# A change to a kernel

A Trainium2 kernel in raw Bass for eight cores. Each change is traced through the code before it is run; then its result is given, and at the end why.

## The reference

~~~python
import math
import jax
import jax.numpy as jnp
from jax import lax
import numpy as np
D_MODEL = 1024
BATCH = 16
SEQ = 2048
DEPTH = 1
DEC_BATCH = 4
DEC_SEQ = 4096
PAST_LEN = 128
D_FF = 2816
CHUNK = 128
A_WIDTH = 512
A_GROUPS = 8
A_GROUP_DIM = A_WIDTH // A_GROUPS
B_HEADS = 4
HEAD_DIM = 64
B_QK = B_HEADS * 2 * HEAD_DIM
B_V = B_HEADS * 2 * HEAD_DIM
Q_BLOCK = 128
N_BUCKETS = 32
MAX_DISTANCE = 128
IN_COLS = 2 * A_WIDTH + 2 * B_QK + B_V + 2 * D_MODEL
EPS = 1e-6
kernel_name = "hybrid_sgu_diffattn_macaron_encoder"
def rms_norm(x, g):
    xf = x.astype(jnp.float32)
    y = xf * lax.rsqrt(jnp.mean(xf * xf, axis=-1, keepdims=True) + EPS)
    return (y * g.astype(jnp.float32)).astype(x.dtype)
def swiglu_ffn(x, w_in, w_out):
    gate, up = jnp.split(x @ w_in, 2, axis=-1)
    return (jax.nn.silu(gate) * up) @ w_out
def rel_position_bucket(rel):
    half = N_BUCKETS // 2
    max_exact = half // 2
    bucket = jnp.where(rel > 0, half, 0).astype(jnp.int32)
    n = jnp.abs(rel)
    nf = jnp.maximum(n, 1).astype(jnp.float32)
    large = max_exact + (jnp.log(nf / max_exact) / math.log(MAX_DISTANCE / max_exact)
                         * (half - max_exact)).astype(jnp.int32)
    large = jnp.minimum(large, half - 1)
    return bucket + jnp.where(n < max_exact, n, large)
def spatial_gating(u, v, norm_g, w_s, b_s):
    B, S, _ = v.shape
    vc = rms_norm(v, norm_g).reshape(B, S // CHUNK, CHUNK, A_GROUPS, A_GROUP_DIM)
    s = jnp.einsum('gts,bcsgd->bctgd', w_s, vc) + b_s.T[None, None, :, :, None]
    return u * s.reshape(B, S, A_WIDTH)
def diff_attention(q, k, v, lam, rel_bias):
    B, S, H, _, dh = q.shape
    nq = S // Q_BLOCK
    qb = jnp.moveaxis(q.reshape(B, nq, Q_BLOCK, H, 2, dh), 1, 0)
    kpos = jnp.arange(S, dtype=jnp.int32)
    def one_block(args):
        qblk, start = args
        logits = jnp.einsum('bqhcd,bkhcd->bhcqk', qblk, k,
                            preferred_element_type=jnp.float32)
        qpos = start + jnp.arange(Q_BLOCK, dtype=jnp.int32)
        bias = rel_bias[rel_position_bucket(kpos[None, :] - qpos[:, None])].astype(jnp.float32)
        logits = logits + jnp.transpose(bias, (2, 0, 1))[None, :, None]
        p = jax.nn.softmax(logits, axis=-1)
        w = p[:, :, 0] - lam * p[:, :, 1]
        return jnp.einsum('bhqk,bkhe->bqhe', w.astype(v.dtype), v)
    starts = jnp.arange(nq, dtype=jnp.int32) * Q_BLOCK
    out = lax.map(one_block, (qb, starts))
    return jnp.moveaxis(out, 0, 1).reshape(B, S, H, 2 * dh)
def encoder_layer(x, layer_idx, rel_bias, ffn1_norm, ffn1_w_in, ffn1_w_out, mix_norm, w_in,
                  gate_bias, sgu_norm, sgu_w, sgu_b, q_norm, k_norm, lambda_q1, lambda_k1,
                  lambda_q2, lambda_k2, diff_subln, w_proj_a, w_proj_b, w_out,
                  ffn2_norm, ffn2_w_in, ffn2_w_out, final_norm):
    B, S, _ = x.shape
    x = x + 0.5 * swiglu_ffn(rms_norm(x, ffn1_norm), ffn1_w_in, ffn1_w_out)
    h = rms_norm(x, mix_norm)
    proj = h @ w_in
    c0 = 2 * A_WIDTH
    c1 = c0 + B_QK
    c2 = c1 + B_QK
    c3 = c2 + B_V
    uv, q, k, v, g = jnp.split(proj, [c0, c1, c2, c3], axis=-1)
    u, va = jnp.split(jax.nn.gelu(uv), 2, axis=-1)
    a_out = spatial_gating(u, va, sgu_norm, sgu_w, sgu_b)
    q = rms_norm(q.reshape(B, S, B_HEADS, 2, HEAD_DIM), q_norm) * (HEAD_DIM ** -0.5)
    k = rms_norm(k.reshape(B, S, B_HEADS, 2, HEAD_DIM), k_norm)
    v = v.reshape(B, S, B_HEADS, 2 * HEAD_DIM)
    lambda_init = 0.8 - 0.6 * math.exp(-0.3 * layer_idx)
    lam = (jnp.exp(jnp.sum(lambda_q1.astype(jnp.float32) * lambda_k1.astype(jnp.float32)))
           - jnp.exp(jnp.sum(lambda_q2.astype(jnp.float32) * lambda_k2.astype(jnp.float32)))
           + lambda_init)
    b_out = diff_attention(q, k, v, lam, rel_bias)
    b_out = (rms_norm(b_out, diff_subln) * (1.0 - lambda_init)).reshape(B, S, B_V)
    gates = jax.nn.sigmoid((g + gate_bias).astype(jnp.float32)).astype(x.dtype)
    g_a, g_b = jnp.split(gates, 2, axis=-1)
    merged = g_a * (a_out @ w_proj_a) + g_b * (b_out @ w_proj_b)
    x = x + merged @ w_out
    x = x + 0.5 * swiglu_ffn(rms_norm(x, ffn2_norm), ffn2_w_in, ffn2_w_out)
    return rms_norm(x, final_norm)
def setup_inputs(seed: int = 0) -> dict:
    key = jax.random.key(seed)
    ks = iter(jax.random.split(key, 40))
    nrm = lambda shape, s: jax.random.normal(next(ks), shape, jnp.float32) * s
    gain = lambda shape: 1.0 + nrm(shape, 0.01)
    L = DEPTH
    return {
        "x_prompt": nrm((BATCH, SEQ, D_MODEL), 1.0),
        "x_sample": nrm((DEC_BATCH, DEC_SEQ, D_MODEL), 1.0),
        "rel_bias": nrm((N_BUCKETS, B_HEADS), 0.5),
        "ffn1_norm": gain((L, D_MODEL)),
        "ffn1_w_in": nrm((L, D_MODEL, 2 * D_FF), D_MODEL ** -0.5),
        "ffn1_w_out": nrm((L, D_FF, D_MODEL), D_FF ** -0.5),
        "mix_norm": gain((L, D_MODEL)),
        "w_in": nrm((L, D_MODEL, IN_COLS), D_MODEL ** -0.5),
        "gate_bias": nrm((L, 2 * D_MODEL), 0.02),
        "sgu_norm": gain((L, A_WIDTH)),
        "sgu_w": nrm((L, A_GROUPS, CHUNK, CHUNK), CHUNK ** -0.5),
        "sgu_b": 1.0 + nrm((L, A_GROUPS, CHUNK), 0.02),
        "q_norm": gain((L, HEAD_DIM)),
        "k_norm": gain((L, HEAD_DIM)),
        "lambda_q1": nrm((L, HEAD_DIM), 0.1),
        "lambda_k1": nrm((L, HEAD_DIM), 0.1),
        "lambda_q2": nrm((L, HEAD_DIM), 0.1),
        "lambda_k2": nrm((L, HEAD_DIM), 0.1),
        "diff_subln": gain((L, 2 * HEAD_DIM)),
        "w_proj_a": nrm((L, A_WIDTH, D_MODEL), A_WIDTH ** -0.5),
        "w_proj_b": nrm((L, B_V, D_MODEL), B_V ** -0.5),
        "w_out": nrm((L, D_MODEL, D_MODEL), D_MODEL ** -0.5),
        "ffn2_norm": gain((L, D_MODEL)),
        "ffn2_w_in": nrm((L, D_MODEL, 2 * D_FF), D_MODEL ** -0.5),
        "ffn2_w_out": nrm((L, D_FF, D_MODEL), D_FF ** -0.5),
        "final_norm": gain((L, D_MODEL)),
    }
def reference(x_prompt, x_sample, rel_bias, ffn1_norm, ffn1_w_in, ffn1_w_out, mix_norm, w_in,
              gate_bias, sgu_norm, sgu_w, sgu_b, q_norm, k_norm, lambda_q1, lambda_k1,
              lambda_q2, lambda_k2, diff_subln, w_proj_a, w_proj_b, w_out,
              ffn2_norm, ffn2_w_in, ffn2_w_out, final_norm):
    y_prompt = x_prompt
    y_sample = x_sample
    for l in range(DEPTH):
        layer_params = (ffn1_norm[l], ffn1_w_in[l], ffn1_w_out[l], mix_norm[l], w_in[l],
                        gate_bias[l], sgu_norm[l], sgu_w[l], sgu_b[l], q_norm[l], k_norm[l],
                        lambda_q1[l], lambda_k1[l], lambda_q2[l], lambda_k2[l], diff_subln[l],
                        w_proj_a[l], w_proj_b[l], w_out[l], ffn2_norm[l], ffn2_w_in[l],
                        ffn2_w_out[l], final_norm[l])
        y_prompt = encoder_layer(y_prompt, l, rel_bias, *layer_params)
        y_sample = encoder_layer(y_sample, l, rel_bias, *layer_params)
    return (y_prompt, y_sample)
~~~

## The kernel

This version passes the check below. Parts that the changes do not touch are left out, as marked.

~~~python
import math
import numpy as np
import concourse.bass as bass
import concourse.mybir as mybir
from concourse.bass_utils import run_bass_kernel_spmd
from contextlib import ExitStack
F32 = mybir.dt.float32
BF16 = mybir.dt.bfloat16
AF = mybir.ActivationFunctionType
ALU = mybir.AluOpType
AX = mybir.AxisListType
D = 1024
DFF = 2816
EPS = 1e-6
GELU_A = math.sqrt(0.044715)
GELU_C = math.sqrt(2.0 / math.pi)
LAMBDA_INIT = 0.8 - 0.6 * math.exp(0.0)
NTOK = 6144
ARENA_BYTES = 210944
MASK = -30000.0
class Op:
    __slots__ = ("eng", "fn", "deps", "is_dma", "ch", "ch_idx", "signaled", "tick")
    def __init__(self, eng, fn, is_dma=False, ch=None):
        self.eng = eng
        self.fn = fn
        self.deps = []
        self.is_dma = is_dma
        self.ch = ch
        self.ch_idx = 0
        self.signaled = False
        self.tick = 0
class Prog:
    ENGS = ["pe", "act", "dve", "pool", "sp"]
    def __init__(self, nc):
        self.nc = nc
        self.ops = {e: [] for e in self.ENGS}
        self.last_w = {}
        self.readers = {}
        self.ch_ops = {}
        self.extent = {}
        self.alias = {}
        self.touched = {}
    def place(self, name, lo, hi):
        assert name not in self.extent, name
        self.alias[name] = []
        for other, (a, b) in self.extent.items():
            if a < hi and lo < b:
                self.alias[name].append(other)
                self.alias[other].append(name)
        self.extent[name] = (lo, hi)
    def add(self, eng, fn, reads=(), writes=(), dma_ch=None):
# ... lines 52 to 97 left out
    def emit(self, stack):
        nc = self.nc
        esem = {}
        for e in self.ENGS:
            if e == "sp":
                continue
            esem[e] = stack.enter_context(nc.semaphore("S_" + e))
        chsem = {}
        for i, ch in enumerate(self.ch_ops):
            chsem[ch] = stack.enter_context(nc.semaphore("D%d" % i))
# ... lines 108 to 142 left out
        def _(eng):
            run("pe", eng)
        @block.scalar
        def _(eng):
            run("act", eng)
        @block.vector
        def _(eng):
            run("dve", eng)
        @block.gpsimd
        def _(eng):
            run("pool", eng)
        @block.sync
        def _(eng):
            run("sp", eng)
class Ring:
    def __init__(self, bufs, seq, fill):
        self.seq = seq
        self.fill = fill
        self.loaded = 0
        self.used = 0
        self.where = []
        for i in bufs:
            self._issue(i)
    def _issue(self, buf):
        if self.loaded < len(self.seq):
            self.fill(buf, self.seq[self.loaded])
            self.where.append(buf)
            self.loaded += 1
    def get(self, piece):
        assert self.seq[self.used] == piece, (self.seq[self.used], piece)
        buf = self.where[self.used]
        self.used += 1
        return buf
    def release(self, buf):
        self._issue(buf)
class Recorder:
    def __init__(self):
        self.seq = []
    def get(self, piece):
        self.seq.append(piece)
        return 0
    def release(self, buf):
        pass
class Task:
    __slots__ = ("w", "fn", "deps", "at")
    def __init__(self, w, fn, deps):
        self.w = w
        self.fn = fn
        self.deps = list(deps)
        self.at = None
    def ready(self, now):
        return all(d.at is not None and (lag is None or d.at + lag <= now) for d, lag in self.deps)
class Clock:
    def __init__(self):
        self.now = 0.0
class Filler:
    def __init__(self, tasks, steps, clock, step_us, least_us):
        self.tasks = list(tasks)
        self.total = sum(t.w for t in tasks)
        self.steps = steps
        self.done = 0.0
        self.clock = clock
        self.step_us = step_us
        self.least_us = least_us
# ... lines 207 to 246 left out
def build_program():
    nc = bass.Bass("TRN2", target_bir_lowering=False)
    st = ExitStack()
    H = {}
# ... lines 251 to 259 left out
    ]:
        H[name] = nc.dram_tensor(name, list(shape), F32, kind="ExternalInput")
    y = nc.dram_tensor("y", [NTOK, D], F32, kind="ExternalOutput")
    x1d = nc.dram_tensor("x1d", [NTOK, D], F32)
    x2d = nc.dram_tensor("x2d", [NTOK, D], F32)
    hTd = nc.dram_tensor("hTd", [12, 128, 4096], BF16)
    gscr = nc.dram_tensor("gscr", [4, 128, 512], F32)
    wscr = nc.dram_tensor("wscr", [37, 128, 4096], BF16)
    def bc(h, n, off=0):
        return bass.AP(h, off, [[0, 128], [1, n]])
    with st:
        P = Prog(nc)
        arena = st.enter_context(nc.sbuf_tensor("arena", [128, ARENA_BYTES // 2], BF16))
        PS = [st.enter_context(nc.psum_tensor("ps%d" % i, [128, 1024], F32)) for i in range(4)]
        class Alloc:
            def __init__(self, base, limit=ARENA_BYTES):
                self.off = base
                self.limit = limit
            def __call__(self, name, dtype, shape):
# ... lines 279 to 288 left out
                if dtype == F32:
                    a = a.bitcast(F32)
                if len(shape) == 2:
                    a = a.rearrange("p (a b) -> p a b", a=shape[0])
                elif len(shape) == 3:
                    a = a.rearrange("p (a b c) -> p a b c", a=shape[0], b=shape[1])
                return a
        dry = [False]
        def A(*args, **kw):
            if not dry[0]:
                P.add(*args, **kw)
        def psbank(i):
            return PS[i // 2][:, (i % 2) * 512:(i % 2) * 512 + 512]
        def psbank_bf(i):
            return psbank(i).bitcast(BF16)
# ... lines 304 to 309 left out
        gk = fx("gk", F32, [1])
        gbias = fx("gbias", F32, [16])
        bsT = fx("bsT", F32, [8])
        wsT = fx("wsT", BF16, [8, 128])
        nlam = fx("nlam", F32, [1])
        cpos = fx("cpos", F32, [4])
        cneg = fx("cneg", F32, [4])
        cposm = fx("cposm", F32, [4])
        cnegm = fx("cnegm", F32, [4])
        parc = fx("parc", F32, [1])
        mhalf = fx("mhalf", F32, [8])
        strips = {}
        for side in ("neg", "pos"):
            for part in ("hi", "lo"):
                strips[(side, part)] = fx("strip_" + side + part, BF16, [4, 384])
        f_ss = fx("f_ss", F32, [8])
        f_rs = fx("f_rs", F32, [8])
        RBASE = fx.off
        TBASE = 96544
        fv = Alloc(RBASE)
        wout = fv("wout", BF16, [22, D])
        f_xb = [fv("f_xb%d" % i, F32, [D]) for i in range(3)]
        f_xn = [fv("f_xn%d" % i, BF16, [D]) for i in range(2)]
        xnT = [fv("xnT0", BF16, [8, 1024])]
        fwin = [fv("fwin%d" % i, BF16, [4096]) for i in range(2)]
        f_junk = fv("f_junk", BF16, [D])
        assert fv.off <= RBASE + TBASE
        fv.off = RBASE + TBASE
        xnT.append(fv("xnT1", BF16, [8, 1024]))
        fwin.append(fv("fwin2", BF16, [4096]))
        f_sg = [fv("f_sg%d" % i, F32, [512]) for i in range(2)]
        actT_lo = fv("actTlo", BF16, [11, 1024])
        late_off = fv.off
        actT_hi = fv("actThi", BF16, [11, 1024])
        f_xr = [fv("f_xr%d" % i, F32, [D]) for i in range(3)]
        hst_off = fv.off
        hst = fv("hst", BF16, [8, 512])
        gfin = Alloc(hst_off)("gfin", F32, [D])
        def act_of(slot):
            return (actT_lo, actT_hi)[slot // 11][:, slot % 11, :]
        def act_name(slot):
            return ("actTlo", "actThi")[slot // 11]
        tv = Alloc(RBASE)
        KT = tv("KT", BF16, [4, 4096])
        V = tv("V", BF16, [32, 4, 129])
        wvb_off = tv.off
        QT = [tv("QT%d" % i, BF16, [4, 512]) for i in range(2)]
        wvb = Alloc(wvb_off)("wvb", BF16, [4096])
        QS = [tv("QS%d" % i, BF16, [4, 512]) for i in range(2)]
        PT = [tv("PT%d" % i, BF16, [1024]) for i in range(3)]
        o_sb = tv("o_sb", F32, [2, 4, 129])
        t_o = tv("t_o", F32, [4, 128])
        t_osq = tv("t_osq", F32, [4, 128])
        assert tv.off == RBASE + TBASE
        thT = [tv("thT%d" % i, BF16, [8, 512]) for i in range(2)]
        wp = [tv("wp0", BF16, [4096])]
        hb0_off = tv.off
        obn = tv("obn", BF16, [4, 512])
        boT = tv("boT", BF16, [4, 512])
        assert tv.off == hb0_off + 8192
        hb0 = Alloc(hb0_off)("hb0", BF16, [8, 512])
        AT = [tv("AT%d" % i, BF16, [4, 512]) for i in range(3)]
        wp += [tv("wp%d" % i, BF16, [4096]) for i in range(1, 3)]
        t_r8 = tv("t_r8", F32, [8])
        t_os = tv("t_os", F32, [8])
        late_pre = tv.off
        t_xg = [tv("t_xg%d" % i, F32, [D]) for i in range(2)]
        t_sw = tv("t_sw", F32, [D])
        t_vn = tv("t_vn", BF16, [512])
        t_s1 = tv("t_s1", F32, [512])
        t_A = [tv("t_A%d" % i, BF16, [512]) for i in range(2)]
        t_vs = tv("t_vs", F32, [4])
        t_k8 = [tv("t_k8%d" % i, F32, [8]) for i in range(4)]
        early_pre = tv.off
        t_raw = [tv("t_raw%d" % i, F32, [512]) for i in range(3)]
        t_sq = [tv("t_sq%d" % i, F32, [512]) for i in range(2)]
        t_qn = [tv("t_qn%d" % i, BF16, [512]) for i in range(2)]
        t_qs = [tv("t_qs%d" % i, BF16, [512]) for i in range(2)]
        pv = Alloc(late_pre)
        t_xh = [pv("t_xh%d" % i, F32, [D]) for i in range(2)]
        pv = Alloc(early_pre)
        t_ta = [pv("t_ta%d" % i, F32, [512]) for i in range(2)]
        t_tb = [pv("t_tb%d" % i, F32, [512]) for i in range(2)]
        mT = pv("mT", BF16, [8, 512])
        tmp = Alloc(late_off)
        s_rb = tmp("s_rb", F32, [4])
        s_rbB = tmp("s_rbB", F32, [4, 128])
        s_oh = tmp("s_oh", F32, [512])
# ... lines 398 to 409 left out
        def load_gcol(i, nm):
            A("sp", lambda e: e.dma_start(
                out=gcol[:, i, :], in_=H[nm].ap().rearrange("o (k p) -> p (o k)", p=128),
                allow_slow_non_contiguous=True), writes=[("gcol", i)], dma_ch=("gcol", i))
        load_gcol(0, "ffn1_norm")
        conv = []
        def conv_dma(piece, dst, src):
            i = len(conv)
            def go():
                A("pool", lambda e: e.dma_start(out=dst, in_=src), writes=[("wscr", piece, i)], dma_ch=("cv", i % 6))
                conv_of.setdefault(piece, []).append(("wscr", piece, i))
            conv.append(go)
        conv_of = {}
        Q_P, U_P, VA_P, WK_P, WV_P, OC_P, WO_P = 22, 23, 24, 25, 26, 27, 35
        def conv_ffn(h, base):
            win = h.ap().rearrange("(k p) c -> p k c", p=128)
            for pc in range(11):
                d = wscr.ap()[base + pc].rearrange("p (k c) -> p k c", k=8)
                conv_dma(base + pc, d[:, :, 0:256], win[:, :, pc * 256:(pc + 1) * 256])
                conv_dma(base + pc, d[:, :, 256:512], win[:, :, DFF + pc * 256:DFF + (pc + 1) * 256])
# ... lines 430 to 451 left out
        def convert(n):
            for _ in range(n):
                if conv_next[0] < len(conv):
                    conv[conv_next[0]]()
                    conv_next[0] += 1
        def wload(bufs, nm):
            def fill(i, piece):
                n = 3072 if OC_P <= piece < WO_P else 4096
                A("sp", lambda e: e.dma_start(out=bufs[i][:, 0:n], in_=wscr.ap()[piece][:, 0:n]), reads=list(conv_of[piece]),
                  writes=[nm + str(i)], dma_ch=(nm, i))
            return fill
        nblk = [0]
        def rows(t, b):
            return t.ap()[b * 128:(b + 1) * 128, :]
        def rms_of(src, src_res, n, scale, junk, junk_res, ss, rs, key):
            A("dve", lambda e: e.memset(ss, 0.0), writes=[key])
            A("act", lambda e: e.activation(out=junk, in_=src, func=AF.Square, scale=scale, accum_out=ss),
              reads=[src_res, key], writes=[key, junk_res])
            A("pool", lambda e: e.tensor_scalar(out=ss, in0=ss, scalar1=EPS, scalar2=None, op0=ALU.add),
              reads=[key], writes=[key])
            A("pool", lambda e: e.tensor_tensor(out=rs, in0=ss, in1=mhalf[:, 0:1], op=ALU.pow),
              reads=[key, "mhalf"], writes=[key])
# ... lines 474 to 480 left out
            def scale():
                xn = f_xn[i % 2]
                A("act", lambda e: e.mul(out=xn, in_=src, mul=rs), reads=[src_res, key], writes=["f_xn%d" % (i % 2)])
# ... lines 484 to 488 left out
        def norm_b(i, gi, dst, dst_res):
            xn = f_xn[i % 2]
            bank = 6 + (i % 2)
            for k in range(8):
                A("pe", lambda e, k=k: e.transpose(out=psbank_bf(bank)[:, k * 128:(k + 1) * 128],
                                                   in_=xn[:, k * 128:(k + 1) * 128], identity=idb),
                  reads=["f_xn%d" % (i % 2), "idb"], writes=[("ps", bank)])
            A("dve", lambda e: e.tensor_tensor(
                out=dst, in0=psbank_bf(bank).rearrange("p (k t) -> p k t", k=8),
                in1=gcol[:, gi, :].unsqueeze(2).to_broadcast([128, 8, 128]), op=ALU.mult),
              reads=[("ps", bank), ("gcol", gi)], writes=[dst_res])
        xbn = [0]
        def x_load(src, b):
            i = xbn[0] % 3
            xbn[0] += 1
            A("sp", lambda e: e.dma_start(out=f_xb[i], in_=rows(src, b)),
              reads=[("x2", b)] if src is x2d else [], writes=["f_xb%d" % i], dma_ch=("xb", i))
            return i
        def ffn_stage(second, src, w_in_h, w_out_h, gi, base):
            wo_v = w_out_h.ap().rearrange("(k p) c -> p k c", p=128)
            def wout_load(q, n):
                A("pool", lambda e: e.dma_start(out=wout[:, 2 * q:2 * (q + n), :], in_=wo_v[:, 2 * q:2 * (q + n), :]),
                  writes=[("wout", i) for i in range(q, q + n)], dma_ch=("wout", q))
# ... lines 512 to 514 left out
            def fill(i, piece):
                if not direct[0]:
                    from_scratch(i, piece)
                    return
                direct[0] -= 1
                pc = piece - base
                w = fwin[i].rearrange("p (k c) -> p k c", k=8)
                for x in range(2):
                    A("pool", lambda e, x=x: e.dma_start(out=w[:, :, x * 256:(x + 1) * 256],
                                                         in_=win_v[:, :, x * DFF + pc * 256:x * DFF + (pc + 1) * 256]),
                      writes=["fwin%d" % i] if x == 0 else [("fwin%d" % i, 1)], dma_ch=("fwd", i, x))
            def keep(i, piece):
                A("sp", lambda e: e.dma_start(out=wscr.ap()[piece], in_=fwin[i]), reads=["fwin%d" % i, ("fwin%d" % i, 1)],
                  writes=[("wscr", piece, 0)], dma_ch=("fws", i))
                conv_of[piece] = [("wscr", piece, 0)]
# ... lines 530 to 535 left out
            def res_load(b):
                i = xrn[0] % 3
                xrn[0] += 1
                xr_of[b] = i
                A("sp", lambda e: e.dma_start(out=f_xr[i], in_=rows(src, b)),
                  reads=[("x2", b)] if second else [], writes=["f_xr%d" % i], dma_ch=("xr", i))
            def nload(b):
                loads[b] = x_load(src, b)
            def na(b, later=None):
                state[b] = norm_a(f_xb[loads[b]], "f_xb%d" % loads[b], later)
            def nb(b):
                c, j = b // 8, b % 8
                norm_b(state[b], gi, xnT[c % 2][:, :, j * 128:(j + 1) * 128], ("xnT%d" % (c % 2), j))
            def h_b(b, i):
                j = b % 4
                norm_b(i, 1, hst[:, :, j * 128:(j + 1) * 128], ("hst", j))
                if j == 3:
                    A("sp", lambda e: e.dma_start(out=hTd.ap()[b // 4], in_=hst.rearrange("p k t -> p (k t)")),
                      reads=[("hst", jj) for jj in range(4)], writes=[("hTd", b // 4)], dma_ch="hst")
# ... lines 555 to 579 left out
                    def do_na(b=b):
                        na(b)
                        if b + 3 < 8:
                            nload(b + 3)
# ... lines 584 to 689 left out
        def fbank():
            fbn[0] += 1
            return banks[0][fbn[0] % len(banks[0])]
        def proj_mm(bank, hT, hres, j, w, wres):
            for k in range(8):
                A("pe", lambda e, k=k: e.matmul(out=psbank(bank), lhsT=hT[:, k, j * 128:(j + 1) * 128], rhs=w[:, k, :],
                                                start=(k == 0), stop=(k == 7)), reads=[hres, wres], writes=[("ps", bank)])
        rawn = [0]
        tpn = [0]
        def chain(stages, first=()):
            out = []
            for k, (w, fn, lag) in enumerate(stages):
                out.append(Task(w, fn, [(out[-1], lag)] if k else list(first)))
            return out
        def qk_chain(get, j, dsts, dst_res, gcolq, gres, swap, first=()):
# ... lines 705 to 709 left out
            def s0():
                hT, hres, w, wres = get()
                b = fbank()
                proj_mm(b, hT, hres, j, w, wres)
                A("dve", lambda e: e.tensor_copy(out=raw, in_=psbank(b)), reads=[("ps", b)], writes=[rres])
            def s0b():
                A("act", lambda e: e.activation(out=sq, in_=raw, func=AF.Square), reads=[rres], writes=[sres])
            def s1():
                A("dve", lambda e: e.reduce_sum(out=k8, in_=sq.rearrange("p (g d) -> p g d", g=8), axis=AX.X), reads=[sres],
                  writes=[kres])
                A("pool", lambda e: e.tensor_scalar(out=k8, in0=k8, scalar1=1.0 / 64, scalar2=EPS, op0=ALU.mult, op1=ALU.add),
                  reads=[kres], writes=[kres])
                A("pool", lambda e: e.tensor_tensor(out=k8, in0=k8, in1=mhalf, op=ALU.pow), reads=[kres, "mhalf"],
                  writes=[kres])
# ... lines 724 to 741 left out
            def s3():
                b = fbank()
                srcs = [(qn, nres)] + ([(qs, nsres)] if swap == "both" else [])
                for x, (src, res) in enumerate(srcs):
                    for h in range(4):
                        A("pe", lambda e, x=x, h=h, src=src: e.transpose(
                            out=psbank_bf(b)[:, x * 512 + h * 128:x * 512 + (h + 1) * 128],
                            in_=src[:, h * 128:(h + 1) * 128], identity=idb), reads=[res, "idb"], writes=[("ps", b)])
                for x, (dst, res) in enumerate(zip(dsts, dst_res)):
                    A("dve", lambda e, x=x, dst=dst: e.tensor_scalar(
                        out=dst, in0=psbank_bf(b)[:, x * 512:(x + 1) * 512].rearrange("p (h t) -> p h t", h=4),
                        scalar1=gcolq, scalar2=None, op0=ALU.mult), reads=[("ps", b)] + gres, writes=[res])
# ... lines 754 to 764 left out
        def mix_begin():
            def hfill(i, t):
                A("sp", lambda e: e.dma_start(out=thT[i].rearrange("p k t -> p (k t)"), in_=hTd.ap()[t]),
                  reads=[("hTd", t)], writes=["thT%d" % i], dma_ch=("thT", i))
            mrings["h"] = Ring(range(2), seqs["h"], hfill)
            mrings["w"] = Ring([0], seqs["w"], wload(wp, "wp"))
            A("sp", lambda e: e.dma_start(out=wvb, in_=wscr.ap()[WV_P]), reads=list(conv_of[WV_P]), writes=["wvb"],
              dma_ch="wvb")
        def mix_stage(record):
# ... lines 774 to 784 left out
            A("dve", lambda e: e.memset(V[:, :, :, 128:129], 1.0), writes=[("V", b) for b in range(32)])
            def kv_tasks(t0, nt):
                cell = {}
                tasks = []
# ... lines 789 to 792 left out
                        def get(t=t, j=j, kb=kb):
                            if kb == 0:
                                cell["wk"] = wring.get(WK_P)
                            if j == 0:
                                cell["h"] = hring.get(t0 + t)
                            i = cell["h"]
                            return thT[i], "thT%d" % i, wp[cell["wk"]].rearrange("p (k c) -> p k c", k=8), "wp%d" % cell["wk"]
# ... lines 800 to 823 left out
            def pre_tasks(t, uv_first=()):
                cell = {}
                p = t % 2
                def get():
                    if "h" not in cell:
                        cell["h"] = hring.get(t) if t else 0
                    if "q" not in cell:
                        cell["q"] = wring.get(Q_P)
                    hT, hres = (thT[cell["h"]], "thT%d" % cell["h"]) if t else (hb0, "hb0")
                    return hT, hres, wp[cell["q"]].rearrange("p (k c) -> p k c", k=8), "wp%d" % cell["q"]
# ... lines 834 to 841 left out
                tasks.append(rel)
                nq = len(tasks)
                last = list(uv_first) or [(rel, 0)]
                for j in range(4):
# ... lines 846 to 848 left out
                def end():
                    wring.release(cell["u"])
                    wring.release(cell["v"])
                    if t:
                        hring.release(cell["h"])
# ... lines 854 to 858 left out
            def uv_chain(cell, t, j, first):
                p = t % 3
                xg, xres = t_xg[j % 2], "t_xg%d" % (j % 2)
                ab, ares = t_A[j % 2], "t_A%d" % (j % 2)
                vs, vres = t_vs[:, j:j + 1], ("t_vs", j)
                def mm(which, half):
                    hT, hres = (thT[cell["h"]], "thT%d" % cell["h"]) if t else (hb0, "hb0")
                    if j == 0:
                        cell[which] = wring.get(U_P if which == "u" else VA_P)
                    w = wp[cell[which]].rearrange("p (k c) -> p k c", k=8)
                    b = fbank()
                    proj_mm(b, hT, hres, j, w, "wp%d" % cell[which])
                    A("dve", lambda e: e.tensor_copy(out=xg[:, half * 512:(half + 1) * 512], in_=psbank(b)), reads=[("ps", b)],
                      writes=[xres])
                def a1():
                    A("act", lambda e: e.activation(out=t_sw, in_=xg, func=AF.Square, scale=GELU_A), reads=[xres],
                      writes=["t_sw"])
                def d1():
                    A("dve", lambda e: e.scalar_tensor_tensor(out=t_sw, in0=t_sw, scalar=1.0, in1=xg, op0=ALU.add,
                                                              op1=ALU.mult), reads=["t_sw", xres], writes=["t_sw"])
                def a2():
                    A("act", lambda e: e.activation(out=t_sw, in_=t_sw, func=AF.Tanh, scale=GELU_C), reads=["t_sw"],
                      writes=["t_sw"])
                def d2():
                    A("dve", lambda e: e.scalar_tensor_tensor(out=xg, in0=t_sw, scalar=1.0, in1=xg, op0=ALU.add,
                                                              op1=ALU.mult), reads=["t_sw", xres], writes=[xres])
                    A("dve", lambda e: e.memset(vs, 0.0), writes=[vres])
                def a3():
                    A("act", lambda e: e.activation(out=t_vn, in_=xg[:, 512:1024], func=AF.Square,
                                                    scale=0.5 / math.sqrt(512.0), accum_out=vs),
                      reads=[xres, vres], writes=[vres, "t_vn"])
                    A("pool", lambda e: e.tensor_scalar(out=vs, in0=vs, scalar1=EPS, scalar2=None, op0=ALU.add),
                      reads=[vres], writes=[vres])
                    A("pool", lambda e: e.tensor_tensor(out=vs, in0=vs, in1=mhalf[:, 0:1], op=ALU.pow),
                      reads=[vres, "mhalf"], writes=[vres])
                def d3():
                    A("dve", lambda e: e.scalar_tensor_tensor(out=t_vn, in0=xg[:, 512:1024], scalar=vs, in1=gsgu,
                                                              op0=ALU.mult, op1=ALU.mult),
                      reads=[xres, vres, "gsgu"], writes=["t_vn"])
                def p1():
                    b = fbank()
                    for g in range(8):
                        A("pe", lambda e, g=g: e.matmul(out=psbank(b)[:, g * 64:(g + 1) * 64], lhsT=wsT[:, g, :],
                                                        rhs=t_vn[:, g * 64:(g + 1) * 64], start=True, stop=True),
                          reads=["t_vn", "wsT"], writes=[("ps", b)])
                    A("dve", lambda e: e.tensor_tensor(out=t_s1.rearrange("p (g d) -> p g d", g=8),
                                                       in0=psbank(b).rearrange("p (g d) -> p g d", g=8),
                                                       in1=bsT.unsqueeze(2).to_broadcast([128, 8, 64]), op=ALU.add),
                      reads=[("ps", b), "bsT"], writes=["t_s1"])
                    A("dve", lambda e: e.scalar_tensor_tensor(out=ab, in0=xg[:, 0:512], scalar=0.5, in1=t_s1, op0=ALU.mult,
                                                              op1=ALU.mult), reads=["t_s1", xres], writes=[ares])
                def p2():
                    b = fbank()
                    for c in range(4):
                        A("pe", lambda e, c=c: e.transpose(out=psbank_bf(b)[:, c * 128:(c + 1) * 128],
                                                           in_=ab[:, c * 128:(c + 1) * 128], identity=idb),
                          reads=[ares, "idb"], writes=[("ps", b)])
                    A("act", lambda e: e.copy(out=AT[p][:, :, j * 128:(j + 1) * 128],
                                              in_=psbank_bf(b)[:, 0:512].rearrange("p (c t) -> p c t", c=4)),
                      reads=[("ps", b)], writes=[("AT%d" % p, j)])
                ch = chain([(1.73, lambda: mm("u", 0), 0), (1.73, lambda: mm("v", 1), 0), (0.0, a1, 3.5), (0.0, d1, 2.5),
                              (0.0, a2, 3.5), (0.0, d2, 2.5), (0.0, a3, 3.5), (0.0, d3, 3.0), (0.5, p1, 2.0),
                              (0.25, p2, 4.0)], first)
                for back, mine, theirs in ((1, 2, 5), (1, 6, 8), (2, 0, 8), (2, 8, 9)):
                    if len(uv_done) >= back:
                        ch[mine].deps.append((uv_done[-back][theirs], None))
                uv_done.append(ch)
                return ch
            def post_tasks(t, done_o, end):
# ... lines 928 to 930 left out
                def bo(j):
                    b = fbank()
                    for c in range(4):
                        A("pe", lambda e, c=c: e.transpose(out=psbank_bf(b)[:, c * 128:(c + 1) * 128],
                                                           in_=obn[:, j, c * 128:(c + 1) * 128], identity=idb),
                          reads=[("obn", c), "idb"], writes=[("ps", b)])
                    A("act", lambda e: e.copy(out=boT[:, :, j * 128:(j + 1) * 128],
                                              in_=psbank_bf(b)[:, 0:512].rearrange("p (c t) -> p c t", c=4)),
                      reads=[("ps", b)], writes=[("boT", j)])
                def gate(oc, which):
                    if which == 0 and oc == 0:
                        cell["h"] = hring.get(t)
                    if which == 0:
# ... lines 944 to 952 left out
                    A("act", lambda e: e.activation(out=tt[oc % 2], in_=psbank(b), func=AF.Tanh, scale=0.5,
                                                    bias=gbias[:, 8 * which + oc:8 * which + oc + 1]),
                      reads=[("ps", b), "gbias"], writes=[tres + str(oc % 2)])
                    if oc == 7 and which == 1:
                        hring.release(cell["h"])
                def branch(oc, which):
# ... lines 959 to 967 left out
                    A("dve", lambda e: e.scalar_tensor_tensor(out=tt[oc % 2], in0=tt[oc % 2], scalar=1.0, in1=psbank(b),
                                                              op0=ALU.add, op1=ALU.mult),
                      reads=[("ps", b), tres + str(oc % 2)], writes=[tres + str(oc % 2)])
                    if which == 1:
                        A("dve", lambda e: e.tensor_tensor(out=mT[:, oc, :], in0=t_ta[oc % 2], in1=t_tb[oc % 2], op=ALU.add),
                          reads=["t_ta%d" % (oc % 2), "t_tb%d" % (oc % 2)], writes=[("mT", oc)])
                        wring.release(cell["w"])
                    if oc == 5 and which == 1:
                        xload(0)
                        xload(1)
                def xload(j):
                    A("sp", lambda e: e.dma_start(out=t_xh[j % 2], in_=rows(x1d, 4 * t + j)),
                      reads=[("x1", 4 * t + j)], writes=["t_xh%d" % (j % 2)], dma_ch=("xh", j % 2))
                def wo(j, half):
                    xh, xres = t_xh[j % 2], "t_xh%d" % (j % 2)
                    if j == 0:
                        cell[half] = wring.get(WO_P + half)
# ... lines 985 to 991 left out
                    A("dve", lambda e: e.scalar_tensor_tensor(
                        out=xh[:, half * 512:(half + 1) * 512], in0=psbank(b), scalar=0.5,
                        in1=xh[:, half * 512:(half + 1) * 512], op0=ALU.mult, op1=ALU.add),
                      reads=[("ps", b), xres], writes=[xres])
                    if half == 1:
                        A("sp", lambda e: e.dma_start(out=rows(x2d, 4 * t + j), in_=xh), reads=[xres],
                          writes=[("x2", 4 * t + j)], dma_ch=("xq", j % 2))
                        if j < 2:
# ... lines 1000 to 1010 left out
                for oc in range(8):
                    for f, w in ((gate, 1.73), (branch, 0.87)):
                        for which in range(2):
                            tk = Task(w, lambda oc=oc, which=which, f=f: f(oc, which), last)
                            if (f, oc, which) == (branch, 0, 1):
                                tk.deps = tk.deps + [(last_bo, None)]
                            if (f, oc, which) == (branch, 5, 1) and uv_done:
                                tk.deps = tk.deps + [(uv_done[-1][8], None)]
                            tasks.append(tk)
                            last = [(tk, 0)]
                last = [(last[0][0], 2.0)]
                for j in range(4):
                    for half in range(2):
                        tk = Task(1.73, lambda half=half, j=j: wo(j, half), last)
                        tasks.append(tk)
                        last = [(tk, 0)]
                return tasks
            itn = [0]
            bo_of = [[]]
            def attention(t0, nt, before):
                npair = 2 * nt
                its = [(t, h, c, pr) for t in range(nt) for h in range(4) for c in range(2) for pr in range(npair)]
                per_tile = 8 * npair
                info = {}
                later = []
                combined = [None]
                def qk(i):
                    t, h, c, pr = its[i]
                    n = itn[0]
                    itn[0] += 1
                    pi, slot = n % 2, n % 3
                    q, qs = QT[(t0 + t) % 2], QS[(t0 + t) % 2]
                    qn = "QT%d" % ((t0 + t) % 2), "QS%d" % ((t0 + t) % 2)
                    bands = []
                    for x in range(2):
                        kb = 2 * pr + x
                        d = kb - 4 * t
                        side = "neg" if d <= 1 else "pos"
                        i0, i1 = max(0, d - 1), min(3, d + 1)
                        band = None
                        if i0 <= i1:
                            sc0 = 128 * (1 - (d - i0))
                            nb = 128 * (i1 - i0 + 1)
                            band = (128 * i0, nb, side, sc0)
                        bands.append(band)
                        rw = (c if x == 0 else 1 - c) * 64
                        bank = 2 * pi + x
                        A("pe", lambda e, x=x, kb=kb, rw=rw, bank=bank, band=band: e.matmul(
                            out=psbank(bank), lhsT=KT[rw:rw + 64, h, kb * 128:(kb + 1) * 128],
                            rhs=(q, qs)[x][rw:rw + 64, h, :], start=True, stop=(band is None)),
                          reads=[("KT", kb)] + [(qn[x], j) for j in range(4)], writes=[("ps", bank)])
                    for x, band in enumerate(bands):
                        if band is None:
                            continue
                        c0, nb, side, sc0 = band
                        bank = 2 * pi + x
                        for part in ("hi", "lo"):
                            A("pe", lambda e, part=part, bank=bank, c0=c0, nb=nb, side=side, sc0=sc0: e.matmul(
                                out=psbank(bank)[:, c0:c0 + nb], lhsT=idb, rhs=strips[(side, part)][:, h, sc0:sc0 + nb],
                                start=False, stop=(part == "lo")),
                              reads=["idb", "strip_" + side + part], writes=[("ps", bank)])
                    far = 2 * pr - 4 * t <= 1
                    cross = nt == 8 and (2 * pr) // 16 != t // 4
                    bt, br = (((cpos, "cpos"), (cneg, "cneg")), ((cposm, "cposm"), (cnegm, "cnegm")))[cross][far]
                    A("act", lambda e: e.activation(out=PT[slot], in_=PS[pi][:, :], func=AF.Exp, bias=bt[:, h:h + 1]),
                      reads=[("ps", 2 * pi), ("ps", 2 * pi + 1), br], writes=["PT%d" % slot])
                    info[i] = slot
                def pv(i):
                    t, h, c, pr = its[i]
                    slot = info.pop(i)
                    for x in range(2):
                        kb = 2 * pr + x
                        for qb in range(4):
                            bank = 4 if qb < 3 else 5
                            oc = (qb % 3) * 129
                            A("pe", lambda e, x=x, kb=kb, qb=qb, bank=bank, oc=oc: e.matmul(
                                out=psbank(bank)[:, oc:oc + 129], lhsT=PT[slot][:, x * 512 + qb * 128:x * 512 + (qb + 1) * 128],
                                rhs=V[:, kb, h, :], start=(kb == 0 and qb % 3 == 0), stop=(kb == 2 * npair - 1),
                                skip_group_check=True), reads=["PT%d" % slot, ("V", kb)], writes=[("ps", bank)])
                    if pr == npair - 1:
                        ov = o_sb[:, c].rearrange("p q d -> p (q d)")
                        A("dve", lambda e: e.tensor_copy(out=ov[:, 0:387], in_=psbank(4)[:, 0:387]), reads=[("ps", 4)],
                          writes=[("o_sb", c)])
                        A("dve", lambda e: e.tensor_copy(out=ov[:, 387:516], in_=psbank(5)[:, 0:129]), reads=[("ps", 5)],
                          writes=[("o_sb", c)])
                        if c == 1:
                            later.extend(combine(h))
                def combine(h):
                    os = [("o_sb", 0), ("o_sb", 1)]
                    def c1():
                        A("dve", lambda e: e.reciprocal(out=t_r8.rearrange("p (c q) -> p c q", c=2), in_=o_sb[:, :, :, 128]),
                          reads=os, writes=["t_r8"])
                        A("dve", lambda e: e.tensor_scalar(out=t_r8[:, 4:8], in0=t_r8[:, 4:8], scalar1=nlam[:, 0:1],
                                                           scalar2=None, op0=ALU.mult), reads=["t_r8", "nlam"],
                          writes=["t_r8"])
                        A("dve", lambda e: e.tensor_tensor(out=t_o, in0=o_sb[:, 0, :, 0:128],
                                                           in1=t_r8[:, 0:4].unsqueeze(2).to_broadcast([128, 4, 128]),
                                                           op=ALU.mult), reads=os + ["t_r8"], writes=["t_o"])
                    def c2():
                        for qb in range(4):
                            A("dve", lambda e, qb=qb: e.scalar_tensor_tensor(
                                out=t_o[:, qb, :], in0=o_sb[:, 1, qb, 0:128], scalar=t_r8[:, 4 + qb:5 + qb], in1=t_o[:, qb, :],
                                op0=ALU.mult, op1=ALU.add), reads=os + ["t_r8", "t_o"], writes=["t_o"])
                    def c3():
                        A("dve", lambda e: e.tensor_tensor(out=t_osq, in0=t_o, in1=t_o, op=ALU.mult), reads=["t_o"],
                          writes=["t_osq"])
                        A("dve", lambda e: e.reduce_sum(out=t_os[:, 0:4], in_=t_osq, axis=AX.X), reads=["t_osq"],
                          writes=["t_os"])
                        A("pool", lambda e: e.tensor_scalar(out=t_os[:, 0:4], in0=t_os[:, 0:4], scalar1=1.0 / 128, scalar2=EPS,
                                                            op0=ALU.mult, op1=ALU.add), reads=["t_os"], writes=["t_os"])
                        A("pool", lambda e: e.tensor_tensor(out=t_os[:, 4:8], in0=t_os[:, 0:4], in1=mhalf[:, 0:4], op=ALU.pow),
                          reads=["t_os", "mhalf"], writes=["t_os"])
                    def c4():
                        assert h or all(tk.at is not None for tk in bo_of[0])
                        for qb in range(4):
                            A("dve", lambda e, qb=qb: e.scalar_tensor_tensor(
                                out=obn[:, qb, h * 128:(h + 1) * 128], in0=t_o[:, qb, :], scalar=t_os[:, 4 + qb:5 + qb],
                                in1=gsub, op0=ALU.mult, op1=ALU.mult), reads=["t_os", "t_o", "gsub"], writes=[("obn", h)])
                    return [c1, c2, c3, lambda: None, c4]
                banks[0] = filler_banks
                qk(0)
                qk(1)
                for t in range(nt):
                    tasks = []
                    last = []
                    post = []
                    if t == 0:
                        tasks = list(before)
                    if t + 1 < nt:
                        qt, uv, end = pre_tasks(t0 + t + 1)
                        tasks += qt + uv
                        last = [(end, 0)]
                    if t > 0:
                        done_o = Task(0.0, lambda: None, [])
                        post = post_tasks(t0 + t - 1, [(done_o, 1.0)], last)
                        combined[0] = done_o
                    elif t0 > 0:
                        post = post_tasks(t0 - 1, [], last)
                    bo_of[0] = post[:4]
                    filler = Filler(post[:4] + tasks + post[4:], per_tile - 6 if post else per_tile // 3,
                                    clock, 0.9, 1.15)
                    for s in range(per_tile):
                        i = t * per_tile + s
                        if i + 2 < len(its):
                            qk(i + 2)
                        pv(i)
                        if later:
                            later.pop(0)()
                        if combined[0] is not None and s >= 2 and not later:
                            combined[0].at = clock.now
                            combined[0] = None
                        filler.step(s, its[i][3] == npair - 1)
                    assert not filler.tasks, len(filler.tasks)
                while later:
                    later.pop(0)()
                banks[0] = all_banks
            banks[0] = all_banks
            if not record:
                A("sp", lambda e: e.dma_start(out=hb0.rearrange("p k t -> p (k t)"), in_=hTd.ap()[0]), reads=[("hTd", 0)],
                  writes=["hb0"], dma_ch="hb0")
            kv = kv_tasks(0, 4)
            qt, uv, end = pre_tasks(0, [(kv[12], 0.0)])
# ... lines 1173 to 1176 left out
            qt, uv, end = pre_tasks(4)
            n = len(kv) * 7 // 8
            qt[0].deps.append((kv[n - 6], None))
            run_tasks(kv[:n] + qt + kv[n:], clock)
# ... lines 1181 to 1188 left out
        def pload(out, src, res, slow=False):
            pn[0] += 1
            A("sp", lambda e: e.dma_start(out=out, in_=src, allow_slow_non_contiguous=slow), writes=[res],
              dma_ch=("par", pn[0]))
        def small_loads():
# ... lines 1194 to 1203 left out
            for half in range(2):
                pload(gq[half * 64:(half + 1) * 64, :], H["q_norm"].ap().rearrange("o d -> d o"), ("gq", half))
                pload(gk[half * 64:(half + 1) * 64, :], H["k_norm"].ap().rearrange("o d -> d o"), ("gk", half))
            pload(bsT, H["sgu_b"].ap().rearrange("g t -> t g"), "bsT", True)
            pload(gbias, H["gate_bias"].ap().rearrange("o (k p) -> p (o k)", p=128), "gbias", True)
            load_gcol(1, "mix_norm")
            load_gcol(2, "ffn2_norm")
        def small_rb():
            for h in range(4):
                A("dve", lambda e, h=h: e.memset(s_rbB[0:32, h, :], 0.0), writes=[("s_rbB", h)])
                A("dve", lambda e, h=h: e.tensor_scalar(out=s_rbB[0:32, h, :], in0=s_rbB[0:32, h, :], scalar1=s_rb[0:32, h:h + 1],
                                                        scalar2=None, op0=ALU.add),
                  reads=["s_rb", ("s_rbB", h)], writes=[("s_rbB", h)])
            A("dve", lambda e: e.tensor_copy(out=s_wb, in_=s_w), reads=["s_w"], writes=["s_wb"])
# ... lines 1218 to 1231 left out
        def small_math():
            for res, t, f in ((("gq", 0), gq, 0.125), ("gbias", gbias, 0.5), ("gsgu", gsgu, 0.5),
                              ("gsub", gsub, 1.0 - LAMBDA_INIT)):
                rr = [res] + ([("gq", 1)] if res == ("gq", 0) else [])
                A("dve", lambda e, t=t, f=f: e.tensor_scalar(out=t, in0=t, scalar1=f, scalar2=None, op0=ALU.mult),
                  reads=rr, writes=rr)
            for dst, dres, src, sres in ((cposm, "cposm", cpos, "cpos"), (cnegm, "cnegm", cneg, "cneg")):
# ... lines 1239 to 1298 left out
_CACHE = {}
# ... lines 1300 to 1344 left out
~~~

## The check

Each version is built for the chip and then run in the instruction-level simulator with its race detector on. The run must end, and the outputs must be finite and agree with the reference within bounds. A version can fail by a data race, a semaphore race, a deadlock, NaN or inf, wrong values, a read of memory that it has not written, or a refusal by the build. The simulator fills memory that was never written with NaN and refuses most reads of bytes that still belong to an earlier tile.

## Change 1, to the kernel above

~~~diff
--- before.py
+++ after.py
@@ -325,7 +325,7 @@
         f_ss = fx("f_ss", F32, [8])
         f_rs = fx("f_rs", F32, [8])
         RBASE = fx.off
-        TBASE = 96544
+        TBASE = 98592
         fv = Alloc(RBASE)
         wout = fv("wout", BF16, [22, D])
         f_xb = [fv("f_xb%d" % i, F32, [D]) for i in range(3)]
@@ -356,7 +356,7 @@
         QT = [tv("QT%d" % i, BF16, [4, 512]) for i in range(2)]
         wvb = Alloc(wvb_off)("wvb", BF16, [4096])
         QS = [tv("QS%d" % i, BF16, [4, 512]) for i in range(2)]
-        PT = [tv("PT%d" % i, BF16, [1024]) for i in range(3)]
+        PT = [tv("PT%d" % i, BF16, [1024]) for i in range(4)]
         o_sb = tv("o_sb", F32, [2, 4, 129])
         t_o = tv("t_o", F32, [4, 128])
         t_osq = tv("t_osq", F32, [4, 128])
@@ -376,7 +376,6 @@
         t_xg = [tv("t_xg%d" % i, F32, [D]) for i in range(2)]
         t_sw = tv("t_sw", F32, [D])
         t_vn = tv("t_vn", BF16, [512])
-        t_s1 = tv("t_s1", F32, [512])
         t_A = [tv("t_A%d" % i, BF16, [512]) for i in range(2)]
         t_vs = tv("t_vs", F32, [4])
         t_k8 = [tv("t_k8%d" % i, F32, [8]) for i in range(4)]
@@ -901,12 +900,13 @@
                         A("pe", lambda e, g=g: e.matmul(out=psbank(b)[:, g * 64:(g + 1) * 64], lhsT=wsT[:, g, :],
                                                         rhs=t_vn[:, g * 64:(g + 1) * 64], start=True, stop=True),
                           reads=["t_vn", "wsT"], writes=[("ps", b)])
-                    A("dve", lambda e: e.tensor_tensor(out=t_s1.rearrange("p (g d) -> p g d", g=8),
+                    s1 = xg[:, 512:1024]
+                    A("dve", lambda e: e.tensor_tensor(out=s1.rearrange("p (g d) -> p g d", g=8),
                                                        in0=psbank(b).rearrange("p (g d) -> p g d", g=8),
                                                        in1=bsT.unsqueeze(2).to_broadcast([128, 8, 64]), op=ALU.add),
-                      reads=[("ps", b), "bsT"], writes=["t_s1"])
-                    A("dve", lambda e: e.scalar_tensor_tensor(out=ab, in0=xg[:, 0:512], scalar=0.5, in1=t_s1, op0=ALU.mult,
-                                                              op1=ALU.mult), reads=["t_s1", xres], writes=[ares])
+                      reads=[("ps", b), "bsT"], writes=[xres])
+                    A("dve", lambda e: e.scalar_tensor_tensor(out=ab, in0=xg[:, 0:512], scalar=0.5, in1=s1, op0=ALU.mult,
+                                                              op1=ALU.mult), reads=[xres], writes=[ares])
                 def p2():
                     b = fbank()
                     for c in range(4):
@@ -1029,6 +1029,7 @@
             bo_of = [[]]
             def attention(t0, nt, before):
                 npair = 2 * nt
+                pairs = nt == 4
                 its = [(t, h, c, pr) for t in range(nt) for h in range(4) for c in range(2) for pr in range(npair)]
                 per_tile = 8 * npair
                 info = {}
@@ -1038,7 +1039,7 @@
                     t, h, c, pr = its[i]
                     n = itn[0]
                     itn[0] += 1
-                    pi, slot = n % 2, n % 3
+                    pi, slot = n % 2, n % 4
                     q, qs = QT[(t0 + t) % 2], QS[(t0 + t) % 2]
                     qn = "QT%d" % ((t0 + t) % 2), "QS%d" % ((t0 + t) % 2)
                     bands = []
@@ -1151,7 +1152,11 @@
                                     clock, 0.9, 1.15)
                     for s in range(per_tile):
                         i = t * per_tile + s
-                        if i + 2 < len(its):
+                        if pairs:
+                            if i % 2 == 0 and i + 2 < len(its):
+                                qk(i + 2)
+                                qk(i + 3)
+                        elif i + 2 < len(its):
                             qk(i + 2)
                         pv(i)
                         if later:
~~~

### Trace

**Step 1. The diff, hunk by hunk.**
- `TBASE` goes from 96544 to 98592 (+2048 bytes), which moves everything based on `RBASE + TBASE`.
- `PT` gets four buffers of `[1024]` BF16 instead of three.
- `t_s1` (512 F32, 2048 bytes) leaves the upper mixer view, so `t_A`, `t_vs`, `t_k8` and `early_pre` move relative to `t_vn`.
- `p1` in `uv_chain` writes `xg[:, 512:1024]` instead of `t_s1`, under the name `xres`. The second DVE operation reads both halves.
- `attention` gets `pairs = nt == 4`.
- `slot` becomes `n % 4`; `pi = n % 2` (banks 0,1 or 2,3) stays.
- With `pairs`, even `i` issues `qk(i+2)` and `qk(i+3)`, and odd `i` issues none.

**Step 2. Does the exact layout assertion hold?** The lower mixer view in bytes: KT 32768, V 32·4·129·2 = 33024, QT 8192, QS 8192, PT 4·2048 = 8192, `o_sb` 2·4·129·4 = 4128, `t_o` 2048, `t_osq` 2048. The sum is 98592, so `assert tv.off == RBASE + TBASE` holds. `wvb` spans 8192 bytes, exactly the two QT buffers, as before. The FFN lower view is wout 45056, `f_xb` 12288, `f_xn` 4096, xnT0 16384, two fwin 16384, `f_junk` 2048. That is 96256, below 98592, so the `<=` assertion holds.

**Step 3. Does the arena still hold the upper views?** Mixer, above TBASE: thT 16384, wp0 8192, obn and boT 8192, AT 12288, wp1 and wp2 16384, `t_r8` and `t_os` 64, giving `late_pre` at 61504. Then come `t_xg` 8192, `t_sw` 4096, `t_vn` 1024, `t_A` 2048, `t_vs` 32 (16 rounded up), `t_k8` 128, so `early_pre` is at 77024. The larger overlay is `t_ta`, `t_tb`, `mT` = 16384, ending at 93408. The end relative to RBASE is 192000, equal to the old 96544 + 95456.

The FFN upper view is xnT1 16384, fwin2 8192, `f_sg` 4096, actT 45056, `f_xr` 12288, hst 8192 = 94208. It ends at 98592 + 94208 = 192800, now the larger end. RBASE must therefore be at most 18144.

**Step 4. How large is RBASE?** The printed fixed buffers come to 14604 bytes packed, or 14752 with each rounded up to 32. Strips (12288) and `wsT` (2048) dominate. The few lines before `gk` are left out. From their uses they should hold idb 256, gcol 96, gsgu at most 2048, gsub 512 and gq 4 to 32, about 2944 together. RBASE is then about 17696, and the end about 210496 against 210944: a margin near 448 bytes. Rounding to 64 is excluded, because `o_sb` (4128) would break the exact sum of step 2. The sum rests partly on unseen lines, but nothing printed indicates another fixed buffer. The `tmp` scratch starts at `late_off`, roughly 43 KB below the limit; its printed members are small.

**Step 5. Do moved buffers create untracked overlaps?** `place` compares each new extent with every earlier one and records both directions in `alias`. The names `PT0` to `PT3` are generated by `"PT%d"`, matching `writes=["PT%d" % slot]`. The body of `add` is left out, but tracking uses computed extents rather than fixed pairs, so the new FFN-to-mixer overlaps enter the same table. `gfin` still occupies 4096 bytes inside hst's 8192.

**Step 6. Does `p1` destroy live data in `xg`?** The high half holds the gelu of `va`. Its readers are `a3` (`in_=xg[:, 512:1024]`) and `d3` (`in0=xg[:, 512:1024]`). The chain order is mm, mm, a1, d1, a2, d2, a3, d3, p1, p2. Both readers precede `p1`, and `d3` has put the product in `t_vn`, which feeds the PE. After that only `xg[:, 0:512]` is needed, and s1 does not touch it. `p2` reads only `ab`.

**Step 7. Are the new accesses ordered?** The first DVE operation has `writes=[xres]`, so it follows the readers `a3` (ACT) and `d3` (DVE). The second has `reads=[xres]`, matching that write. The Trainium skill's VectorE page says a same-engine read after write needs a semaphore or equivalent. The read is declared exactly as the former `t_s1` read was, so the tracker receives the same edge under another name. The operands are PSUM plus SBUF for the first and two same-partition SBUF slices for the second; both forms were already in use.

**Step 8. Can another chain reuse `xg` too soon?** For `j = 0` and `j = 2` the buffer is `t_xg0`. The tuple `(2, 0, 8)` makes the later chain's first mm wait for the task `p1` two chains back, which contains both accesses. At the mixer tail `t_xh` overlays `t_xg`. `xload(0)` is issued in `(branch, 5, 1)`, whose deps include `uv_done[-1][8]`, again `p1`. The removed `t_s1` also served consecutive chains as one buffer; now each chain uses its own, so no constraint is lost.

**Step 9. PT slots in paired issue.** Start: qk0, qk1 fill slots 0, 1. At i=0: qk2, qk3 (slots 2, 3), pv0; at i=1: pv1. At i=2: qk4, qk5 reuse slots 0, 1, whose readers pv0 and pv1 are already recorded. Middle, i=100: qk102 and qk103 use slots 2 and 3, last read by pv98 and pv99. Length is 4·4·2·8 = 256. At i=252 qk254 and qk255 are issued; at i=254 the test 256 < 256 fails, and pv254 and pv255 find their `info`. With nt=8 three slots are live at once, within four. `itn` advances by 256 in the paired call, so parity and slots carry over cleanly.

**Step 10. PSUM banks and deadlock.** At i=0 qk2 writes banks 0,1 after exp0 read them, and qk3 writes banks 2,3 after exp1. PE order is qk(i+2), qk(i+3), pv(i), pv(i+1). qk(i+3) needs exp(i+1), which needs qk(i+1) and, for its slot, pv(i-3); both stand earlier on the PE. exp(i+3) needs pv(i-1), also earlier. Every edge points backwards in program order, so no cycle forms. The strip matmuls keep their place after their own bank's start matmul.

**Step 11. Tile boundary.** per_tile is 64. At s=62 qk of the next tile's items 0 and 1 is now issued; formerly item 0 at s=62 and item 1 at s=63. Item 0 reads all four j parts of QT (x=0) and QS (x=1), so the deadline for the pre tasks was already s=62. The filler's step budget is 58 or 21. `step` is left out, but its calls and arguments are unchanged. Writes to `QT[(t+1)%2]` come after all of tile t-1's qk records.

**Step 12. Weighing.** No fault follows from the printed lines. The riskiest new access is the in-place write to `xg[:, 512:1024]`, closed by `d3` preceding `p1`, by `writes=[xres]`, and by the `(2, 0, 8)` dependency. The remaining exposure is the FFN view's end, 800 bytes beyond the former maximum, with an estimated margin of some 448 bytes. The forecast is a pass.

Verdict before the run: it passes the check (chance of passing: 88 in 100).

### Result

The version passed the check. It also gave the right result on a Trainium2 chip.

## Why change 1 passed

A near version gave wrong values:

~~~text
output 0 (16, 2048, 1024): relative error 1.953e-01 (under 2e-2 is asked for); farthest at (4, 1330, 328): 1.2936128377914429 for -0.33221951127052307
output 1 (4, 4096, 1024): relative error 3.779e-03 (under 2e-2 is asked for); farthest at (2, 3471, 727): 0.22807399928569794 for 0.20738479495048523
~~~

From that version to this one:

~~~diff
--- before.py
+++ after.py
@@ -326,5 +326,5 @@
         f_rs = fx("f_rs", F32, [8])
         RBASE = fx.off
-        TBASE = 96544
+        TBASE = 98592
         fv = Alloc(RBASE)
         wout = fv("wout", BF16, [22, D])
@@ -357,5 +357,5 @@
         wvb = Alloc(wvb_off)("wvb", BF16, [4096])
         QS = [tv("QS%d" % i, BF16, [4, 512]) for i in range(2)]
-        PT = [tv("PT%d" % i, BF16, [1024]) for i in range(3)]
+        PT = [tv("PT%d" % i, BF16, [1024]) for i in range(4)]
         o_sb = tv("o_sb", F32, [2, 4, 129])
         t_o = tv("t_o", F32, [4, 128])
@@ -377,5 +377,4 @@
         t_sw = tv("t_sw", F32, [D])
         t_vn = tv("t_vn", BF16, [512])
-        t_s1 = tv("t_s1", F32, [512])
         t_A = [tv("t_A%d" % i, BF16, [512]) for i in range(2)]
         t_vs = tv("t_vs", F32, [4])
@@ -902,10 +901,11 @@
                                                         rhs=t_vn[:, g * 64:(g + 1) * 64], start=True, stop=True),
                           reads=["t_vn", "wsT"], writes=[("ps", b)])
-                    A("dve", lambda e: e.tensor_tensor(out=t_s1.rearrange("p (g d) -> p g d", g=8),
+                    s1 = xg[:, 512:1024]
+                    A("dve", lambda e: e.tensor_tensor(out=s1.rearrange("p (g d) -> p g d", g=8),
                                                        in0=psbank(b).rearrange("p (g d) -> p g d", g=8),
                                                        in1=bsT.unsqueeze(2).to_broadcast([128, 8, 64]), op=ALU.add),
-                      reads=[("ps", b), "bsT"], writes=["t_s1"])
-                    A("dve", lambda e: e.scalar_tensor_tensor(out=ab, in0=xg[:, 0:512], scalar=0.5, in1=t_s1, op0=ALU.mult,
-                                                              op1=ALU.mult), reads=["t_s1", xres], writes=[ares])
+                      reads=[("ps", b), "bsT"], writes=[xres])
+                    A("dve", lambda e: e.scalar_tensor_tensor(out=ab, in0=xg[:, 0:512], scalar=0.5, in1=s1, op0=ALU.mult,
+                                                              op1=ALU.mult), reads=[xres], writes=[ares])
                 def p2():
                     b = fbank()
@@ -1040,5 +1040,5 @@
                     n = itn[0]
                     itn[0] += 1
-                    pi, slot = n % 2, n % 3
+                    pi, slot = n % 2, n % 4
                     q, qs = QT[(t0 + t) % 2], QS[(t0 + t) % 2]
                     qn = "QT%d" % ((t0 + t) % 2), "QS%d" % ((t0 + t) % 2)
~~~

The easiest place to break is the probability buffer under paired issue. For `nt == 4`, both versions record `qk(i + 2)` and `qk(i + 3)` before `pv(i)` at even i. Items i to i+3 are then live at once, so four buffers are needed. `slot = n % 4` with `PT` over `range(4)` provides them: `qk(3)` writes `PT3`, and `PT0` is rewritten only by `qk(4)`, recorded after `pv(0)`.

The near version kept `n % 3` and three buffers. There item 3's Exp was recorded into `PT0` before `pv(0)` read it, so `V` of item 0 was multiplied by item 3's exponentials. The same happens at each even i with i+3 in range; odd items stay intact. The name tracker orders accesses as recorded, so it orders this wrong sequence faithfully: finite wrong values, with no race reported.

The message fits. Output 0, with 2048 tokens per sequence (four tiles), is off by 1.953e-01. Output 1, with 4096 tokens (`nt` 8), takes the single-issue branch, needs three buffers, and is within bounds at 3.779e-03. The deciding rule, from the code: a slot's next write must be recorded after its last reader.

The trace in hindsight. The forecast was right. Step 9 decided it: it ran the paired issue, placed qk2 and qk3 in slots 2 and 3, and showed slots 0 and 1 reused only at i=2, after pv0 and pv1. It counted three live slots for nt=8; for the paired branch the same trips give four. Recounted and equal: 98592, 96256, 93408, 192800, 14604, and 102 and 103 taken modulo 4. Step 4 rested partly on a guess about left-out fixed buffers, steps 5 and 7 on the unseen body of `add`, step 11 on the unseen `step`. The result settles that the arena fits and that the in-place write to `xg[:, 512:1024]` is sound; the exact margin of about 448 bytes remains an estimate.

To carry over. When a software pipeline issues producers in pairs ahead of a consumer, count the items live just before each consumer is recorded and compare that with the modulus of the buffer index. A tracker that follows recorded order will not report an overwrite recorded too early.
